# A change to a kernel

A Trainium2 kernel in raw Bass. Each change is traced through the code before it is run; then its result is given, and at the end why.

## The inputs

From the reference program:

~~~python
D_MODEL = 1024
BATCH = 1
SEQ = 512
DEPTH = 2
N_A_LAYERS = DEPTH // 2
N_B_LAYERS = DEPTH - N_A_LAYERS
HEAD_DIM = 64
RWKV_HEADS = D_MODEL // HEAD_DIM
DECAY_LORA = 64
AAA_LORA = 64
GATE_LORA = 160
ATTN_HEADS = D_MODEL // HEAD_DIM
KV_HEADS = 4
GROUP = ATTN_HEADS // KV_HEADS
WINDOW = 128
BLOCK = 128
D_FF = 2816
CONV_WIDTH = 3
RMS_EPS = 1e-6
GN_EPS = 64e-5
NEG_INF = -1e30
CHUNK = 64
Q_BLOCK = 128
N_BUCKETS = 32
MAX_DISTANCE = 128
A_HEADS = 4
A_HEAD_DIM = 64
A_V_DIM = 2 * A_HEAD_DIM
A_WIDTH = A_HEADS * A_V_DIM
B_HEADS = 8
B_HEAD_DIM = 64
B_WIDTH = B_HEADS * B_HEAD_DIM
IDX_HEADS = 8
IDX_DIM = 64
TOPK_MAX = 256
BIAS_HEADS = A_HEADS + B_HEADS
L0_WIDTH = A_WIDTH + B_WIDTH
L0_SIZES = (A_HEADS * 2 * A_HEAD_DIM, A_HEADS * 2 * A_HEAD_DIM, A_WIDTH,
            B_WIDTH, B_HEAD_DIM, B_HEAD_DIM,
            IDX_HEADS * IDX_DIM, IDX_DIM, IDX_HEADS,
            L0_WIDTH)
L0_COLS = sum(L0_SIZES)
C_HEADS = 16
C_NOPE = 64
C_ROPE = 32
C_V = 64
def setup_inputs(seed=0):
    out = dict(first_inputs(seed))
    for name, value in second_inputs(seed + 1).items():
        if name != "x":
            out[name + "_2"] = value
    return out
def setup_inputs(seed=0):
    import zlib
    import numpy as np
    out = dict(_drawn_inputs(seed))
    spreads = {}
    factors = {'w_decay1': 8.0,
     'w_decay2': 8.0,
     'sinks': 8.0,
     'conv_b': 3.357,
     'rel_bias_2': 3.871,
     'e_norm_2': 8.0,
     'e_lam_q1_2': 8.0,
     'e_lam_k1_2': 8.0,
     'e_lam_q2_2': 8.0,
     'e_lam_k2_2': 8.0,
     'e_subln_2': 8.0,
     'o_norm_2': 8.0,
     'o_q_norm_2': 8.0,
     'o_kv_norm_2': 8.0,
     'final_norm_2': 2.829}
    for name, (base, spread) in spreads.items():
        noise = np.random.default_rng([zlib.crc32(name.encode()), seed]).standard_normal(out[name].shape)
        drawn = base * np.exp(spread * noise) if base else spread * noise
        out[name] = __import__('jax').numpy.asarray(drawn.astype(out[name].dtype))
    for name, factor in factors.items():
        out[name] = (out[name] * factor).astype(out[name].dtype)
    return out
~~~

## The kernel

This version passes the check below. Parts that the changes do not touch are left out, as marked.

~~~python
from contextlib import ExitStack
import numpy as np
import concourse.bass as bass
from concourse import mybir
F32 = mybir.dt.float32
I32 = mybir.dt.int32
ALU = mybir.AluOpType
ACT = mybir.ActivationFunctionType
AX = mybir.AxisListType
P = 128
T = 512
D = 1024
KT = D // P
DFF = 2816
FT = DFF // P
HD = 64
CH = 64
NC = T // CH
PAIRS = D // (2 * HD)
QB = T // P
# ... lines 21 to 74 left out
    at, n = {}, 0
    for name, a in parts.items():
        at[name] = (n, a.shape[1])
        n += a.shape[1]
    return at, np.concatenate([np.asarray(a, np.float32) for a in parts.values()], 1)
CR_AT, CR = packed(consts_rwkv())
# ... lines 81 to 89 left out
NV = _n
# ... lines 91 to 95 left out
VEC0 = CONST0 + max(CR.shape[1], 2432)
DER0 = VEC0 + NV
WORK0 = DER0 + 64
ARENA = 52992
# ... lines 100 to 104 left out
        self.sem, self.names, self.next = sem, names, 0
        self.index = {n: i for i, n in enumerate(names)}
        assert len(self.index) == len(names)
    def at(self, turn, name):
        return turn * len(self.names) + (self.index[name] + 1)
    def done(self, instruction, name):
        assert self.names[self.next % len(self.names)] == name, (self.names[self.next % len(self.names)], name)
        self.next += 1
        instruction.then_inc(self.sem, 1)
class Counts:
    def __init__(self, sem, turns):
        self.sem, self.next = sem, 0
        self.steps = [(turn, n) for turn, names in enumerate(turns) for n in names]
        self.value = {x: i + 1 for i, x in enumerate(self.steps)}
    def at(self, turn, name):
        return self.value[turn, name]
    def done(self, instruction, name):
        assert self.steps[self.next][1] == name, (self.steps[self.next], name)
        self.next += 1
        instruction.then_inc(self.sem, 1)
class Turns:
    def __init__(self, sem, names, before=0):
        self.sem, self.names, self.before, self.next = sem, names, before, 0
    def at(self, layer, i, s, name):
        n = len(self.names)
        return i * (2 * n) + ((layer * SEVENS + s + self.before) * n + self.names.index(name) + 1)
    def done(self, instruction, name):
        assert self.names[self.next % len(self.names)] == name, name
        self.next += 1
        instruction.then_inc(self.sem, 1)
class Kernel:
    def __init__(self, nc, ctx, ins, out):
        self.nc, self.ins, self.out, self.ctx = nc, ins, out, ctx
        self.arena = ctx.enter_context(nc.sbuf_tensor("arena", [P, ARENA], F32))
        self.ps = ctx.enter_context(nc.psum_tensor("banks", [P, 8, T], F32))
        self.landed = [self.sem(f"slab_landed{s}") for s in range(RING)]
# ... lines 141 to 143 left out
        self.ring = [self.at(RING0 + s * N_LORA, N_LORA) for s in range(RING)]
        self.eps, self.eps_gn = self.der(60), self.der(61)
    def sem(self, name):
        return self.ctx.enter_context(self.nc.semaphore(name))
    def at(self, off, *shape):
        n = int(np.prod(shape))
        assert off + n <= ARENA, (off, shape)
        v = self.arena[:, off:off + n]
        return v if len(shape) == 1 else v.rearrange(
            "p (a b) -> p a b", a=shape[0]) if len(shape) == 2 else v.rearrange(
            "p (a b c) -> p a b c", a=shape[0], b=shape[1])
    def vec(self, name, col=0, n=1):
        return self.arena[:, VEC0 + VEC[name][0] + col:VEC0 + VEC[name][0] + col + n] if isinstance(col, int) \
            else self.arena[:, bass.ds(col + (VEC0 + VEC[name][0]), n)]
# ... lines 158 to 173 left out
NAMES = ["TH", "TA", "BL", "SG", "CS", "K", "SQ", "INV", "KKN", "K2", "BN", "RK", "R", "V", "KC", "BC", "G0", "G1", "BON0", "BON1",
         "VT", "KTM", "TI", "Y", "YSQ"]
DEC0 = TILE0 + len(NAMES) * T
AR0 = DEC0 + NC * (CH + 1)
GA0 = AR0 + 2 * NC * P
XZ0 = GA0 + NC * 320
SM0 = XZ0 + 3 * T
RWKV_END = SM0 + 2 * CH + 64
XG0 = RWKV_END
assert XG0 + KT * T <= ARENA, RWKV_END
assert AR0 + KT * T <= XZ0
# ... lines 185 to 191 left out
LAST = LEVELS[-1]
# ... lines 193 to 197 left out
LEVEL_DVE = (["bonus", "gram_b0", "gram_k0", "z_first", "x_first", "gram_b1", "gram_k1"]
             + [f"{w}{lv}_{g}" for lv in LEVELS[:-1] for g in range(2) for w in "ZX"]
             + [f"Z{LAST}_0", f"Z{LAST}_1"])
SCAN_PE = ["xu0", "xu1", "mr0", "keys", "mr1", "side", "first"] + [f"state{c}" for c in range(1, NC - 1)] + ["y"]
SCAN_ACT = ["xu0", "xu1"]
# ... lines 203 to 212 stand in the diff
    def __init__(self, k):
        self.k = k
        self.dense_pe = Steps(k.sem("mix_projected"), DENSE)
        self.side_pe = Steps(k.sem("mix_side_summed"), SIDE)
# ... lines 217 to 229 left out
        self.start_pe = Steps(k.sem("start_pe"), ["sum", "spread", "hidden", "parts", "gate"])
        self.start_act = Steps(k.sem("start_act"), START_ACT)
        self.start_dve = Steps(k.sem("start_dve"), START_DVE)
        self.hid_act = k.sem("hidden_act")
        self.masks_loaded = k.sem("masks_loaded")
        self.parts_loaded = k.sem("weight_parts_loaded")
        self.late_loaded = k.sem("late_output_weights_loaded")
# ... lines 237 to 246 stand in the diff
        self.ar = [at(AR0 + i * NC * P, NC, P) for i in range(2)]
        self.ga = at(GA0, NC * 5, CH).rearrange("p (c w) t -> p c w t", c=NC)
        self.at0, self.xu, self.mr = (at(XG0 + i * NC * P, NC, P) for i in range(3))
        self.xb, self.zb, self.zo = (at(XZ0 + i * T, NC, CH) for i in range(3))
        self.ti = self.t["TI"].rearrange("p (c t) -> p c t", c=NC)
        self.s = [at(SM0 + i * CH, CH) for i in range(2)]
        small = SM0 + 2 * CH
        self.last = at(small, NC)
        self.tanh_spare = at(small + 40, 1)
        self.key_root, self.key_var, self.y_root, self.y_var = (at(small + 8 + i * 8, 8) for i in range(4))
        self.ident, self.ones = k.const(CR_AT, "ident"), k.const(CR_AT, "ones")
        self.eye, self.centre = k.const(CR_AT, "eye"), k.const(CR_AT, "centre")
    HEADS = [slice(0, HD), slice(HD, P)]
    PLACES = [(HEADS[0], HEADS[1]), (HEADS[1], HEADS[0])]
# ... lines 261 to 281 stand in the diff
        pe.wait_ge(k.landed[1], 16)
        for t in range(KT):
            pe.wait_ge(V.sem, V.at(0, f"g_mix{t}"))
            pe.matmul(ps[:, 1, :], k.ring[1][:, t * P:t * P + P], self.xg[:, t, :], start=t == 0, stop=t == KT - 1)
        for i in range(2):
            for q in range(4):
                o = KT * P + (4 * i + q) * 32
                ins = pe.matmul(ps[32 * q:32 * q + 32, 2, :], k.ring[1][:, o:o + 32], self.xg[:, 4 * i + q, :], start=i == 0,
                                stop=i == 1, tile_position=(0, 32 * q))
        self.start_pe.done(ins, "parts")
    def fold_tensor(self, pe):
        pe.wait_ge(self.hid_act, 2)
        pe.wait_ge(self.masks_loaded, 16)
        self.start_pe.done(pe.matmul(self.k.ps[0:32, 2, :], self.k.const(CR_AT, "fold"), self.hg1, start=True, stop=True), "gate")
    def start_scalar(self, act, x_loaded):
        k, A, V = self.k, self.start_act, self.start_dve
        for t in range(KT):
            act.wait_ge(x_loaded[t], 16)
            if t >= 3:
                act.wait_ge(V.sem, V.at(0, f"sum{t - 2}"))
# ... lines 302 to 312 stand in the diff
        act.activation(self.hg1, ps[:, 2, :], ACT.Copy).then_inc(self.hid_act, 1)
        act.activation(self.hg0, ps[:, 1, :], ACT.Tanh, scale=0.5)
    def fold_scalar(self, act):
        ps, S = self.k.ps, self.start_pe
        act.wait_ge(S.sem, S.at(0, "gate"))
        act.activation(self.hg1[0:32], ps[0:32, 2, :], ACT.Tanh, scale=0.5).then_inc(self.hid_act, 1)
    def start_vector(self, dve, small):
# ... lines 320 to 336 stand in the diff
        V.done(dve.reciprocal(r, r), "inverse")
        own("inverse")
        def step(ins, j):
# ... lines 340 to 363 stand in the diff
        dve.tensor_scalar(k.der(0, 8), k.vec("w0", 0, 8), 0.5, None, ALU.mult)
        dve.tensor_scalar(k.der(8, 8), k.vec("a0", 0, 8), 0.5, None, ALU.mult)
        dve.tensor_scalar(k.der(16, 8), k.vec("k_a", 0, 8), -0.5, 1.0, ALU.mult, ALU.add)
        dve.tensor_scalar(k.der(24, 8), k.vec("k_a", 0, 8), 0.5, None, ALU.mult)
    def gate_vector(self, dve):
        dve.wait_ge(self.masks_loaded, 16)
        dve.wait_ge(self.hid_act, 3)
        dve.tensor_scalar(self.hg0, self.hg0, 0.5, 0.5, ALU.mult, ALU.add)
        self.start_dve.done(dve.tensor_scalar(self.hg1[0:32], self.hg1[0:32], 0.5, 0.5, ALU.mult, ALU.add), "gate")
    def dense_tensor(self, pe, n, first, end):
        k, ps, A = self.k, self.k.ps, self.early_act
        slot, D_ = n % 2, self.dense_pe
        ring = k.ring[slot]
# ... lines 377 to 381 left out
        def mixed(name, t):
            if n == 0:
                pe.wait_ge(self.start_dve.sem, self.start_dve.at(0, f"{name}_mix{t}" if name != "gate" else name))
        for j in range(first, end):
            if j < 8:
                mixed("k", j)
                if j == 0:
                    pe.wait_ge(k.landed[slot], 16 * (n // 2 + 2))
# ... lines 390 to 394 left out
                ins = pe.matmul(ps[:, 4, :], w(8 + j), self.xk[:, j, :], start=j == 0, stop=j == 7)
# ... lines 396 to 399 left out
            elif j == 8:
# ... lines 401 to 408 left out
                if n == 0:
                    pe.wait_ge(self.hid_act, 1)
# ... lines 411 to 460 left out
    def turned_tensor(self, pe, n, names):
        source = {"V": "V", "B": "BC", "K": "KC"}
        for c in range(NC):
            cols = slice(c * CH, c * CH + CH)
            for name in names:
                by = self.centre if name == "V" else self.eye
# ... lines 467 to 471 left out
    def opening_tensor(self, pe, n):
        ps, S, V, E, A = self.k.ps, self.level_pe, self.level_dve, self.early_dve, self.early_act
# ... lines 474 to 476 left out
        if n:
            pe.wait_ge(self.scan_dve.sem, self.scan_dve.at(n - 1, "r1"))
        pe.wait_ge(A.sem, A.at(n, "g"))
        for i in range(2):
            for c in range(4 * i, 4 * i + 4):
                cols = slice(c % 4 * P, c % 4 * P + P)
# ... lines 483 to 489 left out
        self.turned_tensor(pe, n, ("V", "B"))
# ... lines 491 to 504 left out
    def levels_tensor(self, pe, n, fill):
        ps, S, V, A = self.k.ps, self.level_pe, self.level_dve, self.level_act
# ... lines 507 to 513 left out
        def inverse(lv, g, i):
            c = 4 * g + i
            for rows, other in self.PLACES:
                at, by = (other, zo) if lv == LAST else (rows, z)
                ins = pe.matmul(ps[at, 2 * g + 1, i * CH:i * CH + CH], ti[at, c, :], by[at, c, :], start=True, stop=True)
            return ins
        def laid(lv, g):
            if lv < LAST:
                pe.wait_ge(A.sem, A.at(n, f"T{lv}_{g}_1"))
            else:
                pe.wait_ge(A.sem, A.at(n, f"T{LAST}_{g}"))
# ... lines 525 to 551 left out
    def sides_tensor(self, pe, n):
        ps, S, V, ar, vt = self.k.ps, self.level_pe, self.level_dve, self.ar[n % 2], self.by_chunk(self.t["VT"])
        pe.wait_ge(V.sem, V.at(n, "gram_k1"))
        pe.wait_ge(self.turned_act.sem, self.turned_act.at(n, "V"))
        for c in range(NC):
            cols = slice(c * CH, c * CH + CH)
# ... lines 558 to 568 left out
    def scan_tensor(self, pe, n, fill):
        ps, S, V, A, L = self.k.ps, self.scan_pe, self.scan_dve, self.scan_act, self.level_dve
# ... lines 571 to 576 left out
        def at(c):
            return slice(c * CH, c * CH + CH)
# ... lines 579 to 609 left out
        for c in range(1, NC):
# ... lines 611 to 628 left out
            for _ in range(1 if c in (1, 3, 7) else 2):
# ... lines 630 to 633 left out
    def out_tensor(self, pe):
# ... lines 635 to 638 left out
        if t == 0:
            if m % 2 == 0:
                pe.wait_ge(k.landed[m // 2], 16 * (TURN["w_o"] + 1))
            if m < 2:
                pe.wait_ge(self.level_dve.sem, self.level_dve.at(PAIRS - 1, f"gram_k{m}"))
            if m == 3:
                pe.wait_ge(self.tail_dve.sem, self.tail_dve.at(PAIRS - 2, "normed"))
        pe.wait_ge(self.tail_dve.sem, self.tail_dve.at(t, "gated"))
        o = (m % 2 * KT + t) * P
# ... lines 648 to 656 stand in the diff
        self.fold_tensor(pe)
        self.dense_tensor(pe, 0, 10, 13)
        pe.wait_ge(self.masks_loaded, 16)
        self.key_sum_tensor(pe, 0)
# ... lines 661 to 664 left out
        for n in range(PAIRS):
            more = n + 1 < PAIRS
            def last_fill(count):
                if not more:
                    for _ in range(count):
# ... lines 670 to 697 left out
        for _ in range(2):
# ... lines 699 to 703 left out
        k, ps, t = self.k, self.k.ps, self.t
        A, D_, V, S = self.early_act, self.dense_pe, self.early_dve, self.side_pe
# ... lines 706 to 754 left out
        w, bank = {"turned": (0, 5), "rhs": (1, 7)}[name]
# ... lines 756 to 762 left out
        A, V = self.tail_act, self.tail_dve
# ... lines 764 to 768 left out
    def y_root_scalar(self, act, n):
        act.wait_ge(self.tail_pe.sem, self.tail_pe.at(n, "var"))
# ... lines 771 to 777 left out
        S, A, c = self.level_pe, self.level_act, slice(4 * g, 4 * g + 4)
# ... lines 779 to 782 left out
    def z_scalar(self, act, n, g):
        V, A, c = self.level_dve, self.level_act, slice(4 * g, 4 * g + 4)
        act.wait_ge(V.sem, V.at(n, f"Z{LAST - 1}_{g}"))
# ... lines 786 to 836 left out
        k, ps, t, A, V, S = self.k, self.k.ps, self.t, self.early_act, self.early_dve, self.side_pe
        by_chunk, ar = self.by_chunk, self.ar[n % 2]
        r, v = self.key_root, self.key_var
        def own(name):
            dve.wait_ge(V.sem, V.at(n, name))
# ... lines 842 to 900 left out
        k, ps, S, V = self.k, self.k.ps, self.level_pe, self.level_dve
        def own(name):
            dve.wait_ge(V.sem, V.at(n, name))
# ... lines 904 to 911 left out
        V.done(dve.tensor_tensor(self.t[f"BON{n % 2}"], ps[:, 3, :], self.t["V"], ALU.mult), "bonus")
# ... lines 913 to 918 left out
        first = k.const(CR_AT, "levels")[:, 0:CH].bitcast(I32).unsqueeze(1).unsqueeze(1).broadcast_to(every)
# ... lines 920 to 925 left out
    def levels_vector(self, dve, n, fill):
        k, ps, S, V = self.k, self.k.ps, self.level_pe, self.level_dve
# ... lines 928 to 934 left out
        for lv in LEVELS[:-1]:
            for g in range(2):
                dve.wait_ge(S.sem, S.at(n, f"{'AB'[g]}{lv}"))
                found(self.zb, lv, g)
                dve.wait_ge(V.sem, V.at(n, f"Z{lv}_{g}"))
# ... lines 940 to 949 left out
        ps, S, V, ar = self.k.ps, self.scan_pe, self.scan_dve, self.ar[n % 2]
# ... lines 951 to 961 left out
            dve.wait_ge(S.sem, S.at(n, f"state{c - 1}" if c > 1 else "first"))
            V.done(dve.tensor_scalar(self.s[c % 2], ps[:, 2, c * CH - CH:c * CH], self.last[:, c - 1:c], None, ALU.mult), f"state{c}")
            fill(2 + c)
    def tail_vector(self, dve, n, names):
        k, ps, t, V = self.k, self.k.ps, self.t, self.tail_dve
        r, v = self.y_root, self.y_var
        def own(name):
            dve.wait_ge(V.sem, V.at(n, name))
        for name in names:
# ... lines 971 to 987 left out
            elif name == "normed":
                dve.wait_ge(self.tail_pe.sem, self.tail_pe.at(n, "spread"))
                ins = dve.scalar_tensor_tensor(t["Y"], t["Y"], k.vec("gn_g", n), ps[:, self.tail_bank(n), :], ALU.mult, ALU.mult)
            elif name == "biased":
                own("normed")
                ins = dve.scalar_tensor_tensor(t["Y"], t["Y"], k.vec("gn_b", n), t[f"BON{n % 2}"], ALU.add, ALU.add)
            elif name == "gated":
                own("biased")
                ins = dve.tensor_tensor(k.h[:, n, :], t["Y"], t[f"G{n % 2}"], ALU.mult)
# ... lines 997 to 1031 left out
def stream(sp, k, name, first=0, end=None):
    slabs, width = STREAM[name]
    def slab(i, s, source):
        sp.wait_ge(k.used[s], i + TURN[name])
        sp.dma_start(k.ring[s][:, 0:width], source).then_inc(k.landed[s], 16)
# ... lines 1037 to 1050 left out
class Linear:
# ... lines 1052 to 1089 left out
        pe.wait_ge(mix.scan_dve.sem, mix.scan_dve.at(PAIRS - 1, "r0"))
# ... lines 1091 to 1128 left out
    def landed_tensor(self, pe, name, n):
# ... lines 1130 to 1133 left out
    def tile_tensor(self, pe, name, j, ring, m, slot, ready=None, fill=None, count=1):
# ... lines 1135 to 1213 left out
class Down:
# ... lines 1215 to 1220 left out
        self.products, self.parts, self.weights, self.joined = (
            Counts(k.sem(f"down_{n}"), 2 * [x, x, x, y]) for n, x, y in zip(("products", "parts", "weights", "joined"), names, last))
        self.squared = k.sem("down_squared")
        self.part = {n: k.at(HALF0 + i * T // 2, T // 2) for i, n in enumerate(names[1])}
# ... lines 1225 to 1227 left out
    def raw(self, row, odd):
        return self.k.ring[row][:, 0:FT * P].rearrange("p (t c) -> p t c", t=FT)[:, odd::2, :]
    def tensor(self, pe, layer, bridge, n):
        k, ps, up = self.k, self.k.ps, self.up
        S, A, W, J = self.products, self.parts, self.weights, self.joined
# ... lines 1233 to 1235 left out
        def product(n, bank, w, x, first, waits=None, after=None):
# ... lines 1237 to 1302 left out
        product, bank, until = {"p1": ("P1", 0, "c11"), "u2": ("P6", 0, "c12"), "p5": ("P5", 1, "c22"), "u3": ("P7", 0, "c22")}[name]
        S, A, J = self.products, self.parts, self.joined
# ... lines 1305 to 1332 left out
        k, S, W, turn = self.k, self.products, self.weights, 4 * layer + q
# ... lines 1334 to 1336 left out
        for name, x, y, op, own, use in (("S1", a21, a22, ALU.add, None, "P5"), ("S2", self.s["S1"], a11, ALU.subtract, "S1", "P6"),
                                         ("S3", a11, a21, ALU.subtract, None, "P7"),
                                         ("S4", a12, self.s["S2"], ALU.subtract, "S2", "P3")):
# ... lines 1340 to 1345 left out
        ps, S, A, J, o = self.k.ps, self.products, self.parts, self.joined, bridge.o[n]
# ... lines 1347 to 1365 left out
        ps, S, J, o, turn = self.k.ps, self.products, self.joined, bridge.o[n], 4 * layer + 3
# ... lines 1367 to 1382 left out
    for n, (kind, _) in enumerate(BRIDGES):
# ... lines 1384 to 1416 left out
class Bridge:
# ... lines 1418 to 1422 left out
        self.root = k.at(NSQ0 + 4 * T, 32)
        self.o = [k.at(O1, KT, T), k.at(O1, KT, T), k.at(ACTV, KT, T), k.at(O1, KT, T), None, None]
        self.xg = [k.at(O1, KT, T), k.at(O1, KT, T), k.at(O1, KT, T), k.at(O1, KT, T), k.at(PB0, KT, T), k.h]
# ... lines 1426 to 1450 left out
        bank, blocks = self.banks(n, norm)[0], self.blocks(norm)
# ... lines 1452 to 1458 left out
    def spread_tensor(self, pe, n, norm):
        bank, blocks = self.banks(n, norm)[1], self.blocks(norm)
        r, _ = self.factors(norm)
# ... lines 1462 to 1466 left out
    def root_scalar(self, act, n, norm):
        (r, _), b = self.factors(norm), self.blocks(norm)
        act.wait_ge(self.pe.sem, self.pe.at(0, f"{n}.sum{norm}"))
        self.act.done(act.activation(r, self.k.ps[:, self.banks(n, norm)[0], b[0]:b[-1] + 1], ACT.Sqrt, bias=self.k.eps,
                                     scale=1.0 / D), f"{n}.root{norm}")
# ... lines 1472 to 1480 left out
        ps, half = self.k.ps, (LO, HI)[h]
# ... lines 1482 to 1544 left out
    def own(self, dve, n, name):
        dve.wait_ge(self.dve.sem, self.dve.at(0, f"{n}.{name}"))
# ... lines 1547 to 1637 left out
        k, lin, base, bank = self.k, self.lin, BASE["o_o"], self.banks(5, "2")[0]
# ... lines 1639 to 1658 left out
        b, half, bank = self.FINAL[i]
        return self.result[:, b, half * T:half * T + T], self.k.ps[:, bank, :], self.factors("2")[0][:, b:b + 1]
    def final_scalar(self, act):
        act.wait_ge(self.dve.sem, self.dve.at(0, "5.p23"))
        for i in range(0, 2 * QB, 2):
            dst, source, factor = self.final_place(i)
            act.wait_ge(self.pe.sem, self.pe.at(0, f"5.x{i}"))
            self.act.done(act.activation(dst, source, ACT.Copy, scale=factor), f"5.e{i}")
    def final_vector(self, dve):
        for i in range(1, 2 * QB, 2):
            dst, source, factor = self.final_place(i)
# ... lines 1670 to 1672 left out
        for i, (b, half, _) in enumerate(self.FINAL):
# ... lines 1674 to 1683 left out
class ConvUp:
# ... lines 1685 to 1689 left out
        self.weights = Turns(k.sem("up_weights"), ["S1", "S2", "S4", "S3"])
        self.turned, self.crossed = k.sem("up_turned"), k.sem("up_crossed")
        self.part = {n: k.at(HALF0 + i * T // 2, T // 2) for i, n in enumerate(("p1", "p5", "u2", "u3"))}
# ... lines 1693 to 1721 left out
    def tensor(self, pe, layer, bridge, n):
        k, name, base = self.k, f"up{layer}", layer * FT
        pe.wait_ge(self.taps, base * 4 + 8)
        bridge.lin.halves_after(pe, name, bridge, n, UP, self.summed, layer == 1)
        self.slab(pe, layer, 2, k.h, ready=lambda t: bridge.wait_normed(pe, n, t))
        self.slab(pe, layer, 3, k.h)
        for s in range(2):
            self.seven_tensor(pe, layer, 0, s, True)
        with pe.Fori(1, SEVENS // 2) as i:
            for s in range(2):
                self.seven_tensor(pe, layer, i, s)
    def raw(self, s):
        ring = self.k.ring[s][:, 0:16 * P].rearrange("p (m t c) -> p m t c", m=2, t=KT)
        return [ring[:, m, odd::2, :] for m in range(2) for odd in range(2)]
    def seven_tensor(self, pe, layer, i, s, first=False):
        k, ps, S, A, J, W = self.k, self.k.ps, self.products, self.parts, self.joined, self.weights
        a11, a12, _, a22 = self.raw(s)
# ... lines 1739 to 1786 left out
        A, S = self.parts, self.products
        product, bank = {"p1": ("P1", 0), "p5": ("P5", 1), "u2": ("P6", 0), "u3": ("P7", 0), "c21": ("P4", 0)}[name]
# ... lines 1789 to 1794 left out
        J, A = self.joined, self.parts
# ... lines 1796 to 1804 left out
    def seven_scalar(self, act, layer, i, s, conv, first=False):
# ... lines 1806 to 1906 left out
    def weights_vector(self, dve, layer, i, s, first=False):
        k, S, W = self.k, self.products, self.weights
        a11, a12, a21, a22 = self.raw(s % 2)
        dve.wait_ge(k.landed[s % 2], i * 16 + (TURN[f"up{layer}"] + (PLAIN + s) // 2 + 1) * 16)
        for name, x, y, op, own, use in (("S1", a21, a22, ALU.add, None, "P5"), ("S2", self.s["S1"], a11, ALU.subtract, "S1", "P6"),
                                         ("S4", a12, self.s["S2"], ALU.subtract, "S2", "P3"),
                                         ("S3", a11, a21, ALU.subtract, None, "P7")):
# ... lines 1914 to 1950 left out
WIDE = T + 8
# ... lines 1952 to 1980 left out
class Attend:
# ... lines 1982 to 2011 left out
    def weights(self, c, w):
# ... lines 2013 to 2016 left out
    def raw(self, c, w):
# ... lines 2018 to 2045 left out
    def values_tensor(self, pe, c, free):
# ... lines 2047 to 2053 left out
        cols = slice(b * P, b * P + P)
# ... lines 2055 to 2066 left out
    def tensor(self, pe, ready, project, free, more=None):
        for s in range(self.count + 2):
            if s < self.count:
                self.scores_tensor(pe, s, lambda n: ready(s, n))
            project(s)
            if 1 <= s <= self.count:
                self.turned_tensor(pe, s - 1)
            if s >= 2:
                self.values_tensor(pe, s - 2, lambda n: free(s - 2, n))
            if more:
                more(s)
# ... lines 2078 to 2084 left out
    def exps_scalar(self, act, c):
        part = self.couples[c][0]
        for w in range(2):
            act.wait_ge(self.masked.sem, self.masked.at(2 * c + w, "x"))
            raw, p = self.raw(c, w), self.weights(c, w)
            if part.window:
# ... lines 2091 to 2093 left out
                raw = self.k.at(SC0 + w * WIDE, WIDE)[:, 0:wide]
# ... lines 2095 to 2104 left out
    def masks_vector(self, dve, c, sinks=None):
        part, n, b = self.couples[c]
        scale = -(96 ** -0.5) if part.latent else -1.0
        for w in range(2):
            raw = self.raw(c, w)
# ... lines 2110 to 2154 left out
    def tensor(self, pe, first, end, normed=None):
        k = self.k
        for j in range(first, min(end, KT * self.pairs)):
            n, t = j // KT, j % KT
            slot = n % 2
            if normed and n == 0:
                normed(t)
            if t == 0:
                pe.wait_ge(k.landed[slot], 16 * (self.turn + n // 2 + 1))
                if n >= 2:
                    pe.wait_ge(self.copied.sem, self.copied.at(n - 2, "x"))
            ins = pe.matmul(k.ps[:, 6 + n % 2, :], k.ring[slot][:, t * P:t * P + P], k.h[:, t, :], start=t == 0,
                            stop=t == KT - 1)
            if t == 0:
                k.begun(ins, slot)
            if t == KT - 1:
                self.summed.done(ins, "x")
# ... lines 2172 to 2183 left out
class Window:
# ... lines 2185 to 2197 left out
    def kv_tensor(self, pe, bridge):
        k, xg = self.k, bridge.xg[1]
# ... lines 2200 to 2237 left out
    def kv_scalar(self, act, bridge):
        k = self.k
        r, _ = bridge.factors("2")
# ... lines 2241 to 2247 left out
        for b in range(QB):
            act.activation(self.vt[:, b, :], k.ps[:, 2 + b // 2, (b % 2) * 256:(b % 2) * 256 + 256], ACT.Copy,
                           scale=r[:, b:b + 1]).then_inc(self.kv_act, 1)
    def tensor(self, pe, bridge, lin):
        Q, A = self.queries, self.attend
        def free(c, n):
            if n:
                pe.wait_ge(self.out.sem, self.out.at(n - 1, "x"))
        def between(s):
            if s is not None:
                Q.step_tensor(pe, s)
            lin.early_tensor(pe, "o_attn", s, range(KT), self.k.at(MIX0, KT, T),
                             lambda t: pe.wait_ge(self.out.sem, self.out.at(t, "x")), lambda: Q.ready_tensor(pe, PAIRS - 1))
        Q.tensor(pe, 0, Q.AHEAD, lambda t: bridge.wait_normed(pe, 1, t))
        pe.wait_ge(self.kv_act, QB)
        A.tensor(pe, lambda s, n: Q.ready_tensor(pe, n), between, free)
        between(None)
# ... lines 2265 to 2278 left out
class Sevens:
# ... lines 2280 to 2324 left out
    def tensor(self, pe, name, p, j, slab, x, fill=None):
        opened = name in self.streams and p == 0
        k, lin, S, A, W, n = self.k, self.lin, self.products, self.parts, self.weights, self.first[name] + p
        whole = name in self.gates
        V, stage = (self.turned, self.gates.index(name)) if whole else (self.grouped, self.streams.index(name))
        _, slot = lin.landed_tensor(pe, name, slab)
        lin.free_tensor(pe, name, j + 1)
        a11, a12, _, a22 = self.weight_blocks(slab)
        b11, _, b21, b22 = self.input_blocks(x)
        (t1, t2, t3, t4), s = self.t(name), self.s(name)
        y, xa, xb = self.sums(j)
        def product(name, out, w, x, start):
            for q in range(4):
                ins = pe.matmul(out, w[:, q, :], x[:, q, :], start=start and q == 0, stop=q == 3, skip_group_check=not start)
                if name == ("P5" if opened else "P1") and q == 0:
                    k.begun(ins, slot)
                if name == "P4" and q == 2:
                    ins.then_inc(lin.summed, 2)
            S.done(ins, name)
            if fill:
                fill(name)
        if not opened:
            product("P1", y, a11, b11, True)
        pe.wait_ge(W.sem, W.at(n, "S1"))
        pe.wait_ge(V.sem, V.at(stage, "t1" if whole else "t1_3"))
        product("P5", xa, s["S1"], t1, True)
        pe.wait_ge(A.sem, A.at(n, "p1"))
        pe.wait_ge(W.sem, W.at(n, "S2"))
        pe.wait_ge(V.sem, V.at(stage, "t2" if whole else "t2_3"))
        product("P6", y, s["S2"], t2, False)
        pe.wait_ge(A.sem, A.at(n, "p5"))
        pe.wait_ge(W.sem, W.at(n, "S4"))
        product("P3", xa, s["S4"], b22, False)
        pe.wait_ge(A.sem, A.at(n, "u2"))
        pe.wait_ge(W.sem, W.at(n, "S3"))
        pe.wait_ge(V.sem, V.at(stage, "t3" if whole else "t3_3"))
        product("P7", y, s["S3"], t3, False)
        product("P2", xb, a12, b21, False)
        pe.wait_ge(A.sem, A.at(n, "u3"))
        pe.wait_ge(V.sem, V.at(stage, "t4" if whole else "t4_3"))
        product("P4", y, a22, t4, False)
# ... lines 2366 to 2433 left out
    def joined_vector(self, dve, name, p, j, dst):
        S, A, J, n, part = self.products, self.parts, self.joined, self.first[name] + p, self.part(name, p)
        _, xa, xb = self.sums(j)
# ... lines 2437 to 2469 left out
class Second:
# ... lines 2471 to 2519 left out
    def even_in_tensor(self, pe):
# ... lines 2521 to 2524 left out
        ring, slot = lin.landed_tensor(pe, name, 2)
# ... lines 2526 to 2537 left out
        ring, slot = lin.landed_tensor(pe, name, 5)
# ... lines 2539 to 2577 left out
    def even_in_scalar(self, act):
# ... lines 2579 to 2614 left out
        def gate(p, step):
# ... lines 2616 to 2730 left out
    def even_tensor(self, pe):
        k, Q, A = self.k, self.queries, self.even
        def free(c, n):
            pair = c // QB
            if 1 <= pair <= 4:
                pe.wait_ge(self.norm_act.sem, self.norm_act.at(0, f"square{pair - 1}"))
# ... lines 2737 to 2739 left out
        def more(s):
            n = s // 4 - 1
            if s % 4 == 3 and 0 <= n < 4:
                pe.wait_ge(self.norm_act.sem, self.norm_act.at(0, f"square{n}"))
# ... lines 2744 to 2748 left out
            if s % 2 == 0 and 0 <= n < 4:
                pe.wait_ge(self.norm_dve.sem, self.norm_dve.at(0, f"normed{n - 1}" if n else "r3"))
# ... lines 2751 to 2772 left out
    def even_scalar(self, act):
        k, Q, A = self.k, self.queries, self.even
        def more(s):
            Q.step_scalar(act, s, A)
            n = s // 4 - 1
            if s % 4 == 1 and 0 <= n < 4:
                act.wait_ge(self.norm_dve.sem, self.norm_dve.at(0, f"gated{n}"))
                if n >= 2:
                    act.wait_ge(self.norm_pe.sem, self.norm_pe.at(0, f"sum{n - 2}"))
# ... lines 2782 to 2787 left out
    def even_vector(self, dve):
        k, A, V = self.k, self.even, self.norm_dve
        def own(name):
            dve.wait_ge(V.sem, V.at(0, name))
# ... lines 2792 to 2794 left out
        def more(s):
# ... lines 2796 to 2804 left out
            if s == 21:
                r, v = self.factors()
                dve.wait_ge(self.norm_act.sem, self.norm_act.at(0, "root"))
# ... lines 2808 to 2812 left out
            if s % 2 == 1 and 0 <= n < 4:
                dve.wait_ge(self.norm_pe.sem, self.norm_pe.at(0, f"spread{n}"))
# ... lines 2815 to 2824 left out
    def odd_in_tensor(self, pe):
        k, lin, name = self.k, self.lin, "o_in"
        lin.tensor_after(pe, name, self.bridge, 4)
        ring, slot = lin.landed_tensor(pe, name, 2)
# ... lines 2829 to 2837 left out
        ring, slot = lin.landed_tensor(pe, name, 7)
# ... lines 2839 to 2856 left out
    def latent_spread_tensor(self, pe):
        k, V = self.k, self.lat_dve
        r, _ = self.factors()
        pe.wait_ge(V.sem, V.at(0, "r3"))
# ... lines 2861 to 2865 left out
    def odd_in_scalar(self, act):
# ... lines 2867 to 2875 left out
        def gate(p, step):
            if p >= 0:
                self.sevens.gate_scalar(act, name, p, 6 + 2 * p, (self.kg[:, 6 + 2 * p, :], self.kg[:, 7 + 2 * p, :]), step)
        for p in range(4):
# ... lines 2880 to 2883 left out
            if p == 0:
                r, _ = self.factors()
                act.wait_ge(self.lat_pe.sem, self.lat_pe.at(0, "sum"))
# ... lines 2887 to 2894 left out
    def odd_in_vector(self, dve):
        k, lin, bridge, name, V = self.k, self.lin, self.bridge, "o_in", self.lat_dve
        def own(step):
            dve.wait_ge(V.sem, V.at(0, step))
# ... lines 2899 to 2923 left out
        dve.wait_ge(self.lat_act.sem, self.lat_act.at(0, "root"))
# ... lines 2925 to 2934 left out
        dve.wait_ge(self.lat_pe.sem, self.lat_pe.at(0, "spread"))
        for t in range(5):
            gain = k.vec("q_norm", t) if t < 3 else k.vec("kv_norm", t - 3)
# ... lines 2938 to 2952 left out
    def project_tensor(self, pe, n, what):
# ... lines 2954 to 2963 left out
        else:
            w = int(what[1])
            if w == 0:
                pe.wait_ge(k.landed[slot], 16 * (TURN["o_heads"] + n // 2 + 1))
# ... lines 2968 to 3045 left out
    def tensor(self, pe):
        lin, bridge = self.lin, self.bridge
        self.even_in_tensor(pe)
        self.even_tensor(pe)
        for p in range(3):
            self.sevens.tensor(pe, "e_o", p, 2 + 2 * p, 1 + p, self.mix)
        self.odd_in_tensor(pe)
        self.latent_tensor(pe)
        for p in range(3):
            self.sevens.tensor(pe, "o_o", p, 2 + 2 * p, 1 + p, self.mix)
        bridge.final_tensor(pe)
# ... lines 3057 to 3078 left out
def program(nc, ins, out):
    with ExitStack() as ctx:
# ... lines 3081 to 3083 left out
        small = k.sem("small_loaded")
        x_loaded = [k.sem(f"x_loaded{t}") for t in range(KT)]
# ... lines 3086 to 3094 left out
        def _(sp):
            def late_output_part(i, sem, count):
                sp.wait_ge(sem, count)
                c = slice(i * KT, i * KT + KT)
# ... lines 3099 to 3108 stand in the diff
                ring, source = k.ring[p % 2], ins["w_mix"][p, :, :]
                sp.wait_ge(k.used[p % 2], p // 2 + TURN["w_mix"])
                if p < 2:
                    sp.dma_start(ring, source).then_inc(k.landed[p % 2], 16)
                    continue
                sp.dma_start(ring[:, 8 * P:16 * P], source[:, 8 * P:16 * P]).then_inc(k.landed[p % 2], 16)
                for (a, b), step in zip(MIX_PARTS, ("A2", "A4", "B4")):
                    sp.wait_ge(mix.level_pe.sem, mix.level_pe.at(p - 2, step))
                    sp.dma_start(ring[:, a * P:b * P], source[:, a * P:b * P]).then_inc(mix.parts_loaded, 16)
            stream(sp, k, "w_o", 0, 1)
            last = PAIRS - 1
            late_output_part(0, mix.dense_pe.sem, mix.dense_pe.at(last, "v"))
            stream(sp, k, "w_o", 1, 2)
# ... lines 3122 to 3124 left out
            sp.wait_ge(mix.tail_dve.sem, mix.tail_dve.at(last, "gated"))
            sp.dma_start(k.x, ins["x"]).then_inc(xin, 16)
            sp.dma_start(k.arena[:, CONST0:CONST0 + CA.shape[1]], ins["consts_attn"]).then_inc(small, 16)
            for name in list(STREAM)[3:]:
                if name != "e_mid":
                    stream(sp, k, name)
                    continue
                for j, width in enumerate((KT * (VALUES + P), 16 * P, 16 * P, KT * VALUES)):
                    sp.wait_ge(k.used[j % 2], j // 2 + TURN[name])
                    sp.dma_start(k.ring[j % 2][:, 0:width], ins[name][j, :, 0:width]).then_inc(k.landed[j % 2], 16)
# ... lines 3135 to 3141 stand in the diff
            down.tensor(pe, 0, bridge, 1)
            win.kv_tensor(pe, bridge)
            win.tensor(pe, bridge, lin)
            sec.setup_tensor(pe)
# ... lines 3146 to 3151 left out
        def _(act):
            lin.start(act)
            act.wait_ge(zeroed, 1)
            mix.scalar(act, x_loaded)
# ... lines 3156 to 3165 left out
        def _(pool):
# ... lines 3167 to 3174 left out
        def _(dve):
# ... lines 3176 to 3202 left out
def laid_out(i):
# ... lines 3204 to 3208 left out
    vec = {"norm_g": columns(i["norm_g"]), "mu": columns(i["mu"]), "w0": columns(i["w_decay0"]),
# ... lines 3210 to 3243 left out
    qa, ka, va, qb, kb, vb, qi, ki, wi, gate = np.split(e, np.cumsum([512, 512, 512, 512, 64, 64, 512, 64, 8]), 1)
# ... lines 3245 to 3280 left out
~~~

## The check

Each version is built for the chip and then run in the instruction-level simulator with its race detector on. The run must end, and the outputs must be finite and agree with the reference within bounds. A version can fail by a data race, a semaphore race, a deadlock, NaN or inf, wrong values, a read of memory that it has not written, or a refusal by the build. The simulator fills memory that was never written with NaN and refuses most reads of bytes that still belong to an earlier tile.

## Change 1, to the kernel above

~~~diff
--- before.py
+++ after.py
@@ -203,10 +203,12 @@
 SCAN_DVE = ["lasts", "m0", "r0", "m1", "r1"] + [f"state{c}" for c in range(1, NC)]
 TAIL_PE = ["var", "spread"]
 TAIL_ACT = ["y", "y_square", "y_root"]
-START_ACT = [f"square{t}" for t in range(KT)] + ["root"]
-START_DVE = ([f"sum{t}" for t in range(1, KT)] + ["mu_w", "mu_a", "var", "inverse", "r0", "r1", "r2", "r3", "rest"]
-             + [f"h{t}" for t in range(KT)] + [f"before{t}" for t in range(KT)] + ["first"]
-             + [f"{x}_mix{t}" for x in "kgrv" for t in range(KT)] + ["gate"])
+START_MIX = (("k", 2), ("g", 5), ("r", 0), ("v", 3))
+START_ACT = [f"square{t}" for t in range(KT)] + ["root", "spread"] + [f"{x}_rest{t}" for x, _ in START_MIX for t in range(KT)]
+START_DVE = (["mu_rest", "gain_w", "gain_a", "gain_rest", "mu_w", "mu_a", "rest_w", "rest_a"] + [f"sum{t}" for t in range(1, KT)]
+             + ["var", "inverse", "r0", "r1", "r2", "r3"] + [f"h{t}" for t in range(KT)]
+             + [f"k_mix{t}" for t in range(KT)] + ["own_part", "prior_part", "hidden"]
+             + [f"{x}_mix{t}" for x in "grv" for t in range(KT)] + ["gate"])
 TAIL_DVE = ["y_var", "y_inverse", "y_r0", "y_r1", "y_r2", "y_r3", "normed", "biased", "gated"]
 MIX_PARTS = [(0, 8), (16, 24), (24, 27)]
 class TimeMix:
@@ -237,10 +239,11 @@
         self.late = k.at(XV0, 4 * KT, P)
         at = k.at
         self.xr, self.xk, self.xv = at(X0, KT, T), at(XK0, KT, T), at(XV0, KT, T)
-        self.xg, self.xx = at(XG0, KT, T), at(AR0, KT, T)
+        self.xg = at(XG0, KT, T)
         self.w_mu, self.w_rest = at(TILE0, KT, P), at(TILE0 + KT * P, KT, P)
         self.ss, self.sq = at(AR0, T), [at(AR0 + T, T), at(AR0 + 2 * T, T)]
         self.factor, self.var = at(SM0, QB), at(SM0 + QB, QB)
+        self.mu_rest, self.gain_mu, self.gain_rest = at(SM0 + 2 * QB, 6 * KT), at(SM0 + 64, 2, KT), at(SM0 + 64 + 2 * KT, 2, KT)
         self.hw, self.hg0, self.hg1 = at(HW0, T), at(HW0 + T, T), at(HW0 + 2 * T, T)
         self.t = {n: at(TILE0 + i * T, T) for i, n in enumerate(NAMES)}
         self.dec = at(DEC0, NC, CH + 1)
@@ -261,21 +264,27 @@
     @staticmethod
     def by_chunk(a):
         return a.rearrange("p (c t) -> p c t", c=NC)
-    def start_tensor(self, pe):
+    def start_tensor(self, pe, x_loaded):
         k, ps, V, S = self.k, self.k.ps, self.start_dve, self.start_pe
+        def hidden(t):
+            pe.wait_ge(x_loaded[t], 16)
+            pe.matmul(ps[:, 3, :], self.w_mu[:, t, :], k.x[:, t, :], start=t == 0, stop=t == KT - 1)
+            return pe.matmul(ps[:, 0, :], self.w_rest[:, t, :], k.x[:, t, :], start=t == 0, stop=t == KT - 1)
+        pe.wait_ge(V.sem, V.at(0, "rest_a"))
+        for t in range(3):
+            hidden(t)
         pe.wait_ge(V.sem, V.at(0, f"sum{KT - 1}"))
         for b in range(QB):
             ins = pe.matmul(ps[:, 6, b:b + 1], self.ss[:, b * P:b * P + P], self.ones[:, 0:1], start=True, stop=True)
         S.done(ins, "sum")
+        hidden(3)
         pe.wait_ge(V.sem, V.at(0, "r3"))
         for b in range(QB):
             ins = pe.matmul(ps[:, 7, b * P:b * P + P], self.factor[:, b:b + 1].broadcast_to([P, P]), self.ident, start=True,
                             stop=True)
         S.done(ins, "spread")
-        for t in range(KT):
-            pe.wait_ge(V.sem, V.at(0, f"h{t}"))
-            pe.matmul(ps[:, 0, :], self.w_rest[:, t, :], k.h[:, t, :], start=t == 0, stop=False)
-            ins = pe.matmul(ps[:, 0, 1:T], self.w_mu[:, t, :], k.h[:, t, 0:T - 1], start=False, stop=t == KT - 1)
+        for t in range(4, KT):
+            ins = hidden(t)
         S.done(ins, "hidden")
     def gate_tensor(self, pe):
         k, ps, V = self.k, self.k.ps, self.start_dve
@@ -302,11 +311,18 @@
             A.done(act.activation(self.sq[t % 2] if t else self.ss, k.x[:, t, :], ACT.Square), f"square{t}")
         act.wait_ge(self.start_pe.sem, self.start_pe.at(0, "sum"))
         A.done(act.activation(self.factor, k.ps[:, 6, 0:QB], ACT.Sqrt, bias=k.eps, scale=1.0 / D), "root")
+        act.wait_ge(self.start_pe.sem, self.start_pe.at(0, "spread"))
+        A.done(act.activation(self.t["YSQ"], k.ps[:, 7, :], ACT.Copy), "spread")
+        out = {"k": self.xk, "g": self.xg, "r": self.xr, "v": self.xv}
+        for name, mix in START_MIX:
+            for t in range(KT):
+                act.wait_ge(V.sem, V.at(0, f"h{t}"))
+                rest = self.mu_rest[:, t + mix * KT:t + mix * KT + 1]
+                A.done(act.activation(out[name][:, t, :], k.h[:, t, :], ACT.Copy, scale=rest), f"{name}_rest{t}")
     def hidden_scalar(self, act):
-        ps, S = self.k.ps, self.start_pe
-        act.wait_ge(S.sem, S.at(0, "hidden"))
-        act.activation(self.hw[0:HD], ps[0:HD, 0, :], ACT.Tanh)
-        act.activation(self.hw[HD:P], ps[HD:P, 0, :], ACT.Copy).then_inc(self.hid_act, 1)
+        act.wait_ge(self.start_dve.sem, self.start_dve.at(0, "hidden"))
+        act.activation(self.hw[0:HD], self.t["Y"][0:HD], ACT.Tanh)
+        act.activation(self.hw[HD:P], self.t["Y"][HD:P], ACT.Copy).then_inc(self.hid_act, 1)
     def gate_scalar(self, act):
         ps, S = self.k.ps, self.start_pe
         act.wait_ge(S.sem, S.at(0, "parts"))
@@ -320,17 +336,25 @@
         k, V, A = self.k, self.start_dve, self.start_act
         def own(name):
             dve.wait_ge(V.sem, V.at(0, name))
+        dve.wait_ge(small, 32)
+        gain = k.vec("norm_g", 0, 8)
+        V.done(dve.tensor_scalar(self.mu_rest, k.vec("mu", 0, 6 * KT), -1.0, 1.0, ALU.mult, ALU.add), "mu_rest")
+        for i, (name, mix) in enumerate((("w", 1), ("a", 4))):
+            V.done(dve.tensor_tensor(self.gain_mu[:, i, :], k.vec("mu", mix * KT, KT), gain, ALU.mult), f"gain_{name}")
+        own("gain_a")
+        V.done(dve.tensor_tensor(self.gain_rest, gain.unsqueeze(1).broadcast_to([P, 2, KT]), self.gain_mu, ALU.subtract), "gain_rest")
+        own("gain_rest")
+        dve.wait_ge(k.landed[0], 16)
+        raw = k.ring[0][:, 0:KT * P].rearrange("p (t m) -> p t m", t=KT)
+        for part, gains, weights in (("mu", self.gain_mu, self.w_mu), ("rest", self.gain_rest, self.w_rest)):
+            for i, name in enumerate("wa"):
+                cols, by = slice(i * HD, i * HD + HD), gains[:, i, :].unsqueeze(2).broadcast_to([P, KT, HD])
+                V.done(dve.tensor_tensor(weights[:, :, cols], raw[:, :, cols], by, ALU.mult), f"{part}_{name}")
         for t in range(1, KT):
             dve.wait_ge(A.sem, A.at(0, f"square{t}"))
             if t > 1:
                 own(f"sum{t - 1}")
             V.done(dve.tensor_tensor(self.ss, self.ss, self.sq[t % 2], ALU.add), f"sum{t}")
-        dve.wait_ge(small, 32)
-        dve.wait_ge(k.landed[0], 16)
-        raw = k.ring[0][:, 0:KT * P].rearrange("p (t m) -> p t m", t=KT)
-        for name, mix, cols in (("mu_w", 1, slice(0, HD)), ("mu_a", 4, slice(HD, P))):
-            mu = k.vec("mu", mix * KT, KT).unsqueeze(2).broadcast_to([P, KT, HD])
-            V.done(dve.tensor_tensor(self.w_mu[:, :, cols], raw[:, :, cols], mu, ALU.mult), name)
         r, v = self.factor, self.var
         dve.wait_ge(A.sem, A.at(0, "root"))
         V.done(dve.tensor_scalar(v, k.ps[:, 6, 0:QB], 1.0 / D, RMS_EPS, ALU.mult, ALU.add), "var")
@@ -340,24 +364,26 @@
             V.done(ins, f"r{j}")
             own(f"r{j}")
         refined(dve, v, r, step)
-        V.done(dve.tensor_tensor(self.w_rest, raw, self.w_mu, ALU.subtract), "rest")
-        own("rest")
         dve.drain().then_inc(k.used[0], 1)
         dve.wait_ge(self.start_pe.sem, self.start_pe.at(0, "spread"))
-        gain = k.vec("norm_g", 0, 8)
         for t in range(KT):
             V.done(dve.scalar_tensor_tensor(k.h[:, t, :], k.x[:, t, :], gain[:, t:t + 1], k.ps[:, 7, :], ALU.mult, ALU.mult),
                    f"h{t}")
-        for t in range(KT):
-            own(f"h{t}")
-            V.done(dve.tensor_tensor(self.xx[:, t, 1:T], k.h[:, t, 0:T - 1], k.h[:, t, 1:T], ALU.subtract), f"before{t}")
-        V.done(dve.tensor_scalar(self.xx[:, :, 0:1], k.h[:, :, 0:1], -1.0, None, ALU.mult), "first")
-        own("first")
-        self.scales_vector(dve)
-        for name, mix, out in (("k", 2, self.xk), ("g", 5, self.xg), ("r", 0, self.xr), ("v", 3, self.xv)):
+        out = {"k": self.xk, "g": self.xg, "r": self.xr, "v": self.xv}
+        for name, mix in START_MIX:
             for t in range(KT):
-                V.done(dve.scalar_tensor_tensor(out[:, t, :], self.xx[:, t, :], k.vec("mu", t + mix * KT), k.h[:, t, :], ALU.mult,
-                                                ALU.add), f"{name}_mix{t}")
+                dve.wait_ge(A.sem, A.at(0, f"{name}_rest{t}"))
+                later = out[name][:, t, 1:T]
+                V.done(dve.scalar_tensor_tensor(later, k.h[:, t, 0:T - 1], k.vec("mu", t + mix * KT), later, ALU.mult, ALU.add),
+                       f"{name}_mix{t}")
+            if name == "k":
+                y, prior, factor = self.t["Y"], self.t["VT"], self.t["YSQ"]
+                self.scales_vector(dve)
+                dve.wait_ge(self.start_pe.sem, self.start_pe.at(0, "hidden"))
+                V.done(dve.tensor_tensor(y, k.ps[:, 0, :], factor, ALU.mult), "own_part")
+                V.done(dve.tensor_tensor(prior, k.ps[:, 3, :], factor, ALU.mult), "prior_part")
+                own("prior_part")
+                V.done(dve.tensor_tensor(y[:, 1:T], y[:, 1:T], prior[:, 0:T - 1], ALU.add), "hidden")
         dve.memset(self.dec[:, :, 0:1], 1.0)
     def scales_vector(self, dve):
         k = self.k
@@ -648,9 +674,9 @@
         ins = pe.matmul(k.ps[:, self.OUT_BANK[m], :], k.ring[m // 2][:, o:o + P], k.h[:, t, :], start=t == 0, stop=False)
         if m == 0 and t == 0:
             k.begun(ins, 0)
-    def tensor(self, pe):
+    def tensor(self, pe, x_loaded):
         self.out_left = list(self.OUT)
-        self.start_tensor(pe)
+        self.start_tensor(pe, x_loaded)
         self.dense_tensor(pe, 0, 0, 8)
         self.gate_tensor(pe)
         self.dense_tensor(pe, 0, 8, 10)
@@ -3099,10 +3125,10 @@
                 sp.dma_start(mix.late[:, c, :], ins["w_o_late"][:, c, :]).then_inc(mix.late_loaded, 16)
             first = CR_AT["head_ones"][0]
             sp.dma_start(k.arena[:, CONST0:CONST0 + first], ins["consts_rwkv"][:, 0:first]).then_inc(small, 16)
+            sp.dma_start(k.arena[:, VEC0:VEC0 + NV], ins["vec"]).then_inc(small, 16)
+            sp.dma_start(k.ring[0][:, 0:KT * P], ins["w_hidden"][:, 0:KT * P]).then_inc(k.landed[0], 16)
             for t in range(KT):
                 sp.dma_start(k.x[:, t, :], ins["x"][:, t, :]).then_inc(x_loaded[t], 16)
-            sp.dma_start(k.arena[:, VEC0:VEC0 + NV], ins["vec"]).then_inc(small, 16)
-            sp.dma_start(k.ring[0][:, 0:KT * P], ins["w_hidden"][:, 0:KT * P]).then_inc(k.landed[0], 16)
             sp.dma_start(k.ring[1][:, 0:KT * 160], ins["w_hidden"][:, KT * P:KT * (P + 160)]).then_inc(k.landed[1], 16)
             sp.dma_start(k.arena[:, CONST0 + first:CONST0 + CR.shape[1]], ins["consts_rwkv"][:, first:]).then_inc(mix.masks_loaded, 16)
             for p in range(PAIRS):
@@ -3135,7 +3161,7 @@
             bridge.final_sync(sp, out, stored)
         @block.tensor
         def _(pe):
-            mix.tensor(pe)
+            mix.tensor(pe, x_loaded)
             lin.tensor_begun(pe, mix)
             lin.tensor_halves(pe, "w_o", k.h, bridge, 0, lambda: pe.wait_ge(small, 48), mix.late)
             up.tensor(pe, 0, bridge, 0)
~~~

### Trace

1. Hunks in order.
- Step lists: START_MIX is new. START_ACT gains spread and 32 rest steps. START_DVE is reordered.
- TimeMix buffers: `self.xx` goes. `mu_rest` takes SM0+8..55, `gain_mu` SM0+64..79, `gain_rest` SM0+80..95.
- start_tensor: the hidden products now read `k.x` into banks 0 and 3.
- start_scalar and hidden_scalar: ACT copies bank 7 to YSQ and writes the (1-mu) parts of xk, xg, xr, xv. The tanh input becomes tile Y.
- start_vector: gains are folded into the weights, the in-place mixes replace xx, and own/prior parts go to Y and VT.
- tensor(): passes `x_loaded`. The sync queue loads vec and w_hidden ahead of x.

2. Step names against code. DVE issues mu_rest, gain_w, gain_a, gain_rest, mu_w, mu_a, rest_w, rest_a, sum1..7, var, inverse, r0..r3, h0..7, k_mix0..7, own_part, prior_part, hidden, then g, r and v mixes, then gate. The list has the same order. ACT issues square0..7, root, spread, then k, g, r, v rests, also as listed. The asserts in `done` hold.

3. Space. SM0 has 2*64+64 = 192 words. The last new word is SM0+95, below `last` at SM0+128. `self.s` overlays SM0..SM0+127 but is written in the scan, which comes after the mixes that read these values. No clash shows.

4. Algebra. With h = x*g*f, the hidden sum is W((1-mu)h) + W(mu*h_prev). `gain_rest` = g - g*mu, so bank 0 holds the current part without f and bank 3 the prior part without f. Bank 7 holds f[n] on every partition. Y = bank0*f, VT = bank3*f, and `y[:, 1:T]` gets `prior[:, 0:T - 1]`. Column 0 keeps only its own part. For the mixes, column 0 is h*(1-mu), equal to the old h + mu*(-h). Columns 1..511 add mu*h_prev. The values agree.

5. DVE read-after-write. gain_rest follows `own("gain_a")`, the weights follow `own("gain_rest")`, and hidden follows `own("prior_part")`. The mix reads h after waiting for ACT's rest, which itself waited for h{t}. `dve.wait_ge(small, 32)` needs both the constants and vec, and both DMAs are issued before x. These are closed.

6. Is there a cycle of waits? PE's first wait is rest_a, and DVE reaches it from small and landed[0], both fed by unconditional DMAs. PE sum needs sum7. ACT square needs sum{t-2}. Root then needs sum, r3 needs root, and spread needs r3. PE's hidden(4..7) needs only x. DVE's own_part waits for hidden, which PE reaches before dense. No cycle.

7. PSUM banks 0 and 3. Both groups run interleaved in different banks, so the start flag of one leaves the other's bits alone. DVE reads both banks after `start_pe.at(0, "hidden")`, and both bank groups are complete by then because matmuls complete in program order. Bank 0's later use comes after PE's wait for hid_act in dense, which now follows DVE's hidden step.

8. Bank 7. ACT does `act.wait_ge(self.start_pe.sem, self.start_pe.at(0, "spread"))` and then reads `k.ps[:, 7, :]`. DVE does `dve.wait_ge(self.start_pe.sem, self.start_pe.at(0, "spread"))` and reads `k.ps[:, 7, :]` for h0, on the same 128 partitions. Does any line order the two? ACT's spread step increments start_act, but DVE's next wait on start_act is k_rest0, after h7. ACT waits for h0 only after its copy. So both engines start reading one bank on the same semaphore value. The Trainium skill's page "PSUM — Partial Sum Buffer" counts two different engines on one bank and quadrant at once as a collision, reads against reads included, and says the hardware does not arbitrate. Whether the check's detector reports read against read is not printed, but the order is absent.

9. The x buffer. PE now reads `k.x[:, t, :]` in hidden(t). Previously only ACT's squares and DVE's h steps read it at the start. Who overwrites x? `self.xr` is at X0. The definition of `k.x` is left out, but the sync queue reloads it whole with `sp.dma_start(k.x, ins["x"])` after the last gated step, so its bytes are lost during the mix. The name X0 fits an alias with xr. Assuming that alias, the new writer is ACT's r_rest{t}.
- First trips: r_rest0 follows k_rest7 on ACT, so every h is done and DVE's reads of x are safe. Tiles 0..3 were read by PE before the spread matmul. ACT waited for spread and matmuls complete in order, so these are safe too.
- Middle and last trips: r_rest4..7 write xr tiles 4..7. PE's hidden(4..7) is issued after spread and reads x tiles 4..7. ACT waits only on `h{t}`, which needs spread and never `hidden`. DVE's wait for hidden comes before own_part, but no ACT wait before r_rest reaches that step.
So a write and a read of the same words have no order. The old code had no such pair, as DVE wrote xr after its own h steps and PE read h. Timing probably keeps the values right, because 16 ACT copies go first, but nothing guarantees it.

10. Remaining places. YSQ and VT at the start: DVE reads YSQ at own_part after k_rest, which follows ACT's spread copy in order, so that is ordered. Y is read by ACT after start_dve hidden. w_mu and w_rest overlay tiles TH..SG, which the early steps write after hid_act, later than hidden. ACT Copy with a [P,1] scale is an ordinary per-partition operand. `used[0]` is still raised after the drain, by when rest_a has read the ring. xk, xg and xv are written by ACT and then DVE on a waited step.

11. Weighing. The arithmetic, counters and waits for progress hold up. Two unordered pairs stand out: ACT and DVE both on bank 7 straight after spread, certain to lack an order from the printed lines, and ACT's r_rest4..7 against PE's reads of x, if xr shares x's bytes as the reload suggests. Bank 7 is met first. Either one falls under a data race, and the forecast is that the detector reports one of them.

Verdict before the run: it fails with a data race (chance of passing: 17 in 100).

### Result

The version failed with a data race.

~~~text
PsumBankConflict: PSUM bank conflict (core 0): Activation READ(banks) and the earlier DVE READ(banks) both use PSUM bank 7, partitions 0-31, and nothing orders them: the earlier instruction is DVE instruction #31 and engine Activation is only synchronized with DVE instructions through #23.
Prior Instruction I-12690 : DVE TensorScalarPtr out=[dt.float32@arena_set+7680:[[52992, 128], [1, 512]]] in=[dt.float32@arena_set+3584:[[52992, 128], [1, 512]], dt.float32@arena_set+17543:[[52992, 128], [1, 1]], dt.float32@banks_set+3584:[[4096, 128], [1, 512]]] op0=AluOpType.mult reverse0=False op1=AluOpType.mult reverse1=False apply_transpose=False is_tensor_scalar_addr=False is_scalar_tensor_tensor=True is_tensor_tensor_scan=False negate_second_output=False  update:S[start_dve]++1
Current Instruction I-9594 : ACT Activation wait:S[start_pe]>=2 out=[dt.float32@arena_set+40206:[[52992, 128], [1, 512]]] in=[dt.float32@banks_set+3584:[[4096, 128], [1, 512]], 0, 1, 0] func=ActivationFunctionType.Copy  update:S[start_act]++1
~~~

## Trying a fix

Step 8 found it: ACT's bank 7 copy waits for `S[start_pe]>=2`, while DVE #31 is h7 and ACT is ordered only through #23. DVE must wait for ACT's `spread` before h0. Step 9's likely x/xr overlap also needs `r_rest` to wait for `hidden`.

~~~diff
--- before.py
+++ after.py
@@ -316,4 +316,6 @@
         out = {"k": self.xk, "g": self.xg, "r": self.xr, "v": self.xv}
         for name, mix in START_MIX:
+            if name == "r":
+                act.wait_ge(self.start_pe.sem, self.start_pe.at(0, "hidden"))
             for t in range(KT):
                 act.wait_ge(V.sem, V.at(0, f"h{t}"))
@@ -367,4 +369,5 @@
         dve.drain().then_inc(k.used[0], 1)
         dve.wait_ge(self.start_pe.sem, self.start_pe.at(0, "spread"))
+        dve.wait_ge(A.sem, A.at(0, "spread"))
         for t in range(KT):
             V.done(dve.scalar_tensor_tensor(k.h[:, t, :], k.x[:, t, :], gain[:, t:t + 1], k.ps[:, 7, :], ALU.mult, ALU.mult),
~~~

ACT's copy now completes before DVE reads bank 7, and PE's reads of x complete before `r_rest0`. Neither wait closes a cycle: `spread` precedes ACT's waits on h, and `hidden` needs only x and earlier PE work. No counts or space change. The remaining risk is bank 3: left-out lines of `dense_tensor` may write it while DVE still reads it for `prior_part`. Chance of passing: 72 in 100.

The patched version passed the check.

The run confirms that the patched version passes the check; it was not run on a chip. The wait for `spread` before h0 cures the bank 7 pair and gives up any overlap of ACT's copy with the h steps. The wait before `r_rest0` also holds back tiles 0 to 3, which PE had already read. It rests on a guess at `X0` and `k.x`, and no run tested it alone.

## Why change 1 failed

The Trainium skill's page "PSUM — Partial Sum Buffer" gives the rule: two engines on one bank and quadrant at once collide, reads included. A chip would be harmed too when the reads overlap: status 1004 and mostly wrong read data. No chip run is shown. In the printed start steps before change 1, only DVE read bank 7 after the spread, so no order between readers was needed.

The trace in hindsight. Step 8 decided it, with the bank, the ACT copy and the missing order; it spoke of `h0` first, and the message reports `h7`, which the same missing wait leaves unordered. The result settles step 8's doubt: the detector does report read against read. Step 9's second pair, `r_rest4..7` against PE's reads of `k.x`, was not reached by the failing run. It rests on left-out lines, since neither `X0` nor the definition of `k.x` is printed. The patched version orders it with a wait for "hidden", but its pass does not show that the two buffers overlap. Steps 3, 7 and 10 lean partly on left-out scan, dense and early lines.

To carry over. When a second engine is given a read of a PSUM bank and quadrant that another engine already accesses, look for an order between the two accesses, by a direct wait or through a chain of waits; a shared wait on the producer does not order them. When a read of a buffer moves to another engine, check the waits of the later writer of those bytes.
